# A change to a kernel

A Trainium2 kernel in raw Bass. Each change is traced through the code before it is run; then its result is given, and at the end why.

## The inputs

From the reference program:

~~~python
D_MODEL = 1024
BATCH = 1
SEQ = 1024
DEPTH = 1
DEC_BATCH = 8
DEC_SEQ = 4
PAST_LEN = 512
PAGE_SIZE = 128
CONV_W = D_MODEL // 4
POOL_W = D_MODEL // 4
N_HEADS = 8
HEAD_DIM = (D_MODEL - CONV_W - POOL_W) // N_HEADS
NSA_W = N_HEADS * HEAD_DIM
KV_HEADS = 2
GQA_GROUP = N_HEADS // KV_HEADS
KV_W = KV_HEADS * HEAD_DIM
CONV_WIDTH = 31
CONV_BUF = CONV_WIDTH - 1
POOL_WINDOWS = (2, 4, 8, 16)
POOL_GROUP_W = POOL_W // len(POOL_WINDOWS)
POOL_BUF = max(POOL_WINDOWS) - 1
CMP_STRIDE = 16
CMP_BLOCK = 2 * CMP_STRIDE
SLC_BLOCK = 64
SLC_TOPK = 16
WINDOW = 512
Q_BLOCK = 128
NUM_BUCKETS = 32
MAX_DISTANCE = 128
D_FF = -(-(8 * D_MODEL) // (3 * 256)) * 256
EPS = 1e-6
NEG = -1e30
FORCE = 1e4
OFF_POOL = 2 * CONV_W
OFF_Q = OFF_POOL + POOL_W
OFF_KV = OFF_Q + NSA_W
OFF_GATE = OFF_KV + 6 * KV_W
IN_W = OFF_GATE + 3 * N_HEADS
kernel_name = 'hybrid_conv_pool_nsa_decoder_step'
~~~

The reference program's inputs, by name, type and shape:

~~~text
x_prompt: float32 [1, 1024, 1024]
x_sample: float32 [8, 4, 1024]
cache_cmp_kv: float32 [1, 40, 128, 2, 2, 64]
cache_slc_kv: float32 [1, 40, 128, 2, 2, 64]
cache_win_kv: float32 [1, 8, 512, 2, 2, 64]
state_conv: float32 [1, 8, 30, 256]
state_pool: float32 [1, 8, 15, 256]
page_table: int32 [8, 4]
rel_bias: float32 [32, 8]
norm1: float32 [1, 1024]
w_in: float32 [1, 1024, 2072]
conv_dw: float32 [1, 31, 256]
conv_b: float32 [1, 256]
conv_ln_g: float32 [1, 256]
conv_ln_b: float32 [1, 256]
pool_w: float32 [1, 4, 64, 64]
pool_scale: float32 [1, 256]
cmp_pe_k: float32 [1, 32, 64]
cmp_wk: float32 [1, 32, 64, 64]
cmp_pe_v: float32 [1, 32, 64]
cmp_wv: float32 [1, 32, 64, 64]
w_out: float32 [1, 1024, 1024]
norm2: float32 [1, 1024]
w_gu: float32 [1, 1024, 5632]
w_down: float32 [1, 2816, 1024]
final_norm: float32 [1024]
~~~

## The kernel

This version passes the check below. Parts that the changes do not touch are left out, as marked.

~~~python
import math
from contextlib import ExitStack
import numpy as np
import concourse.bass as bass
from concourse import mybir
F32 = mybir.dt.float32
F32R = mybir.dt.float32r
I32 = mybir.dt.int32
ALU = mybir.AluOpType
ACT = mybir.ActivationFunctionType
AX = mybir.AxisListType.X
P = 128
D = 1024
T = 1024
NB, NS = 8, 4
TS = NB * NS
TT = T + TS
NT = T // P
KD = D // P
PAST, PAGE = 512, 128
NPG = PAST // PAGE
CONV_W, POOL_W, NH, HD, KVH = 256, 256, 8, 64, 2
GQ = NH // KVH
CW, CB = 31, 30
PB = 15
# ... lines 26 to 30 left out
KF = DFF // P
EPS, NEG = 1e-6, -1e30
OFF_POOL, OFF_Q = 2 * CONV_W, 2 * CONV_W + POOL_W
OFF_KV = OFF_Q + NH * HD
KVC = 6 * KVH * HD
KVG = KVC + 3 * NH
IN_W = OFF_KV + KVG
NCH = TT // 3
GE, UE = CB + NS, PB + NS
# ... lines 40 to 42 left out
FT = 2
NF = KF // FT
NLOOP = (NF - 3) // 2
WB = KD
WGU, WDN = 2 * FT, KD
# ... lines 48 to 50 left out
C_ID, C_OH, C_MN, C_MW, C_MC = 0, 128, 416, 480, 484
C_GM, C_VA, C_IW, C_FX, C_SEL, C_END = 612, 636, 637, 639, 669, 925
CMPN = 15
KC_L = NB * PAST + TT
KC_N = KC_L // STRIDE - 1
# ... lines 56 to 100 left out
def tile_rows(i):
    return P if i < NT else TS
SJOBS = [(G, br) for G in range(2) for br in range(3)]
NSJ = len(SJOBS)
# ... lines 105 to 108 left out
    cols = [(c, min(P, w - c)) for c in range(0, w, P)]
    return [cols[k:k + 4] for k in range(0, len(cols), 4)]
BOTH = 2
ORDER = [(0, 1), (0, 2), (BOTH, 0), (1, 1), (1, 2)]
# ... lines 113 to 138 left out
JOBS = [x for _, _, jobs, _ in steps() for x in jobs]
JOB = {x: k for k, x in enumerate(JOBS)}
NJ = len(JOBS)
LASTJOB = {n: k for k, (n, _) in enumerate(JOBS)}
def score_places():
    places, last, at = [], [0] * 4, 0
# ... lines 145 to 157 left out
U_Q, U_K, U_V, U_G = 6, 10, 14, 16
# ... lines 159 to 166 left out
            keys += [("P", j, k) for k in range(len(s_groups(j)))]
# ... lines 168 to 194 left out
def build(nc, A, out):
    ctx = ExitStack()
    with ctx:
        def sem(name):
            return ctx.enter_context(nc.semaphore(name))
        def at(name, shape, offset, dt=F32):
            return nc.alloc_sbuf_tensor_at(name, shape, dt, offset=offset)
# ... lines 202 to 205 left out
        bank = [t[:, 512 * k:512 * k + 512] for t in (psA, psB, psC, psD) for k in range(2)]
        scores = [psA, psB]
        cpk = at("cpk", [P, C_END], 16512)
        avg = at("avg", [P, P], 20224)
        featT = at("featT", [P, KD, TT], 20736)
        gB = at("gB", [P, D], 54528)
        small = at("small", [P, 64], 58624)
        nmax = at("nmax", [P, 4], 58880)
        mhalf, epsc = small[:, 0:1], small[:, 1:2]
        stat, ms, rstd = small[:, 2:11], small[:, 11:20], small[:, 20:29]
# ... lines 216 to 220 left out
        ident = cpk[:, C_ID:C_ID + P]
        M_Q, M_K, M_C, M_Z, M_S, M_L = 58912, 75808, 84256, 92704, 121376, 125952
# ... lines 223 to 303 left out
                wide[:, pj - 2, b, :].rearrange("p (n c) -> p n c", n=NPG)
        fH = at("fH", [P, KD, TT], M_Q, F32R)
        fL = at("fL", [P, KD, TT], M_Z, F32R)
# ... lines 307 to 323 stand in the diff
            "tri_in table_mm table_ev stab_mm stab_ev fvec_ev fvec_out btab_in tsel_done prep "
            "sq_done ms_done rstd_done xn_done turn_x evac_xa evac_xd state_turn state_ev "
            "z_mm zH_done zL_done sig_done glu_done uq_ev kv_ev kvt_mm kvt_a kvt_d perm_done valid_done last_out "
            "dve pool pairsum pool_d conv_done mean_mm yc_done sq2_done var_mm std_done norm_done silu_in lin_done "
# ... lines 328 to 340 stand in the diff
            if key in DRAINED_D:
                eng.wait_ge(s["turn_drain_d"], DRAINED_D[key])
            else:
                eng.wait_ge(s["turn_drain"], DRAINED_A[key])
        def z_order(m):
            return (1, 2, 0) if m == U_V + 1 else (0, 1, 2)
# ... lines 347 to 358 left out
        def ffn_order(eng, gu, dn):
            gu(0, WB)
            gu(1, WB + WGU)
            at = WB + 2 * WGU
            with eng.Fori(0, NLOOP) as t:
                for x in range(2):
                    w = t * (2 * (WGU + WDN)) + (at + (WGU + WDN) * x)
                    dn(t * 2 + x, w)
                    gu(t * 2 + (x + 2), w + WDN)
            f = 2 * NLOOP
            at += f * (WGU + WDN)
            dn(f, at)
            gu(f + 2, at + WDN)
            dn(f + 1, at + WDN + WGU)
            dn(f + 2, at + 2 * WDN + WGU)
        @block.sync
        def _(sp):
            def load_x(dst, i):
                n = tile_rows(i)
                src = A["x_prompt"][0, P * i:P * i + P, :] if i < NT else A["x_sample"].rearrange("b t d -> (b t) d")
                return sp.dma_start(dst[0:n, :], src)
# ... lines 380 to 458 left out
            def load_pages(pj):
# ... lines 460 to 462 left out
                for b in range(4):
# ... lines 464 to 470 left out
                    else:
                        sp.dma_start(slot[:, :, :], A["cache_win_kv"][0, 4 * G + b].rearrange(
# ... lines 473 to 478 left out
            sp.wait_ge(s["score_mm"], NSJ + NJ)
            def raw(w, par):
# ... lines 481 to 492 stand in the diff
                             ).then_inc(s[f"raw_in{m % 2}"], 16)
                for g in range(KVH):
# ... lines 495 to 503 stand in the diff
            def load_dn(f, w):
                for m in range(KD):
# ... lines 506 to 518 stand in the diff
        @block.tensor
        def _(pe):
            def turn_tile(dst, src, n):
                return pe.transpose(dst, src, ident[0:n, 0:n])
            def turn_norm(xs, done, filled, eva, evd, between):
                for i in range(NT + 1):
                    n = tile_rows(i)
                    pe.wait_ge(s[done], i + 1)
                    if i >= 2:
                        pe.wait_ge(s[eva], i - 1)
                        pe.wait_ge(s[evd], i - 1)
                    for k in range(KD):
                        b = bank[4 + 2 * (i % 2) + k // 4]
                        mm = turn_tile(b[:, P * (k % 4):P * (k % 4) + n], xs[i % 2][0:n, P * k:P * k + P], n)
                    mm.then_inc(s[filled], 1)
                    between(i)
            def tables():
# ... lines 536 to 538 left out
                for c in range(CMPN):
                    at = -(CBLK - 1) - STRIDE * (c - 8) - DLO
                    mm = pe.matmul(bank[1][:, NH * c:NH * c + NH], distt[:, at:at + P], rbias, start=True, stop=True)
                mm.then_inc(s["table_mm"], 1)
            def states():
# ... lines 544 to 550 left out
                for c in range(2):
                    mm = turn_tile(bank[7][:, 120 * c:120 * c + 120], stin[0:120, 2, P * c:P * c + P], 120)
                mm.then_inc(s["state_turn"], 1)
# ... lines 554 to 558 left out
            def z_chunk(m, n):
                c0, w = chunks[n]
                if n == 0 and m == U_V + 1:
                    pe.wait_ge(s["std_done"], 1)
                for k in range(KD):
                    for wt, mv in ((zH, xH), (zH, xL), (zL, xH)):
                        mm = pe.matmul(bank[3 * (m % 2) + n][:, 0:w], wt[:, m % 2, k, :], mv[:, k, c0:c0 + w],
# ... lines 566 to 754 left out
            def p_score(n, r):
# ... lines 756 to 761 left out
                else:
# ... lines 763 to 767 left out
                    for c in range(0, w, half_w):
                        cols = slice(k0 + c, k0 + c + half_w)
                        pe.matmul(sc[:, c:c + half_w], qS[:, g, r, :], kH[:, br - 1, g, cols], start=True, stop=False)
                        mm = pe.matmul(sc[:, c:c + half_w], qS[:, g, r, :], kL[:, br - 1, g, cols], start=False, stop=True)
                mm.then_inc(s["score_mm"], 1)
            def p_values(n, x):
# ... lines 774 to 777 left out
                if br == 0:
                    mm = pe.matmul(o, vcBD, pt, start=False, stop=False)
                else:
                    first = x == 0 and (g, br) == ORDER[0]
                    if first and i == 0:
                        pe.wait_ge(s["v_pad"], 4)
                    elif first:
                        pe.wait_ge(s["o_ev"], i)
                    kt = x if br == 1 else i + 1 - g_width(n) // P + x
                    vc = 256 * br + P * g
                    mm = pe.matmul(o, kvtok[:, kt, vc:vc + P], pt, start=first,
                                   stop=((g, br) == ORDER[-1] and x == len(g_tiles(n)) - 1))
                mm.then_inc(s["probT_used"], 1)
# ... lines 791 to 806 left out
            def unit_chunk(par, nk, mH, mL, n, ready):
                at, cw = chunks[n]
                for k in range(nk):
                    ready(n, k)
                    for wt, mv in ((wH, mH), (wH, mL), (wL, mH)):
                        mm = pe.matmul(bank[3 * par + n][:, 0:cw], wt[:, par, k, :], mv[:, k, at:at + cw],
                                       start=(k == 0 and mv is mH and wt is wH), stop=(k == nk - 1 and wt is wL))
                if n == 2:
                    mm.then_inc(s["unit_mm"], 1)
            def unit(w, par, nk, mH, mL, free, ready=lambda n, k: None):
                pe.wait_ge(s["wL_done"], w + 1)
# ... lines 818 to 865 stand in the diff
                last = not isinstance(f, int) or f < NF - 1
                pe.wait_ge(s["aL_done"], (f + 1) * (3 * FT))
                par = dn_par[0] % 2
                dn_par[0] += 1
                for m in range(KD):
                    if m >= 2 or not last:
                        D_ = f * KD + (m - 2)
# ... lines 873 to 889 stand in the diff
                sc_.wait_ge(s[f"z_in{m % 3}"], 32 * (m // 3 + 1))
                if m >= 2:
                    sc_.wait_ge(s["z_mm"], 3 * (m - 1))
                w = P if m < U_G else 3 * NH
                sc_.copy(zH[:, m % 2, :, 0:w], zraw[:, m % 3, :, 0:w]).then_inc(s["zH_done"], 1)
            def evac_x(p):
                n = tile_rows(p)
                sc_.wait_ge(s["turn_x"], p + 1)
                for hf in range(2):
# ... lines 899 to 916 left out
            for m in range(NU):
# ... lines 918 to 920 left out
                for x, n in enumerate(z_order(m)):
                    c0, w = chunks[n]
# ... lines 923 to 936 left out
                    elif m < U_G:
                        if m == U_V and n == 0:
                            sc_.wait_ge(s["fvec_out"], 16)
                        dst = (keysC, keysT, valsT)[(m - U_K) // 2][:, (m - U_K) % 2]
# ... lines 941 to 1054 left out
            def p_exp(n, r):
# ... lines 1056 to 1073 left out
                sc_.activation(prob(n, r)[:, 0:w], p_scores(n, r)[:, 0:w], ACT.Exp,
                               bias=nmax[:, job % 4:job % 4 + 1], scale=-1.0, accum_out=psums[q % 4][:, r:r + 1]).then_inc(s["exp_done"], 1)
            def out_tile(i):
                sc_.wait_ge(s["probT_used"], OUT_AFTER[i] + 1)
                sc_.copy(featT[:, 4:8, P * i:P * i + P], bank[6].rearrange("p (r t) -> p r t", r=GQ)
                         ).then_inc(s["o_ev"], 1)
            def round_w(w, par, nk):
                sc_.wait_ge(s[f"raw_in{par}"], half(w, par) * 48 + 48)
                if not (isinstance(w, int) and w < 2):
                    sc_.wait_ge(s["unit_mm"], w - 1)
                sc_.copy(wH[:, par, 0:nk, :], wraw[:, par, 0:nk, :]).then_inc(s["wH_done"], 1)
            late_exp = []
            for _, _, jobs, tiles in steps():
# ... lines 1087 to 1089 left out
                for n, x in tiles:
# ... lines 1091 to 1098 left out
                    else:
                        nturn[0] += 1
                    for o, last in OUT_AFTER.items():
# ... lines 1102 to 1115 stand in the diff
                    sc_.wait_ge(s["o_ev"], NT)
                sc_.copy(fH[:, k, :], featT[:, k, :]).then_inc(s["mixH_done"], 1)
# ... lines 1118 to 1141 stand in the diff
                for x in range(2 * FT):
# ... lines 1143 to 1154 stand in the diff
                            sc_.copy(aH[:, par, x // 2, at:at + cw], hid[:, n, :]).then_inc(s["aH_done"], 1)
            def dn(f, w):
                for m in range(KD):
                    if m < KD - 1:
                        round_w(w + (m + 1), (m + 1) % 2, FT)
                    elif not isinstance(f, int) or f < NF - 3 + 1:
                        round_w(w + KD, 0, KD)
                    elif f < NF - 1:
# ... lines 1163 to 1171 stand in the diff
            def link(op):
                chain[0] += 1
                op.then_inc(s["dve"], 1)
                dve.wait_ge(s["dve"], chain[0])
            dve.memset(mhalf, -0.5)
            dve.memset(epsc, EPS)
            dve.memset(avg[:, :], 1.0 / CONV_W)
            dve.memset(rbias[32:33, :], 1.0).then_inc(s["prep"], 1)
            def tables():
                dve.wait_ge(s["table_mm"], 1)
                dve.tensor_scalar(fvec, bank[0][0:NH, 0:BAND], -1.0, None, ALU.mult).then_inc(s["fvec_ev"], 1)
# ... lines 1183 to 1194 left out
            def states():
                dve.wait_ge(s["state_turn"], 1)
                for c in range(2):
                    for k in range(2):
                        dst = smp(glu[:, c, :], CB + T, GE, 0, CB)[:, 4 * k:4 * k + 4]
# ... lines 1200 to 1206 left out
            def norm(xs, outs, sq_, ms_, rs_, xn_, filled, evd, gain, base, free, between=lambda i: None, ahead=0):
                for i in range(-ahead, NT + 3):
                    a = i + ahead
                    if a <= NT:
                        dve.wait_ge(s[sq_], base + a + 1)
                        n = tile_rows(a)
                        dve.tensor_scalar(ms[0:n, a:a + 1], stat[0:n, a:a + 1], 1.0 / D, EPS, ALU.mult, ALU.add
                                          ).then_inc(s[ms_], 1)
                    if i < 0:
                        continue
                    n = tile_rows(i)
                    if i >= 2 and filled:
                        p, n1 = i - 2, tile_rows(i - 2)
                        dve.wait_ge(s[filled], p + 1)
                        if callable(evd):
                            evd(p)
                        else:
                            dve.tensor_copy(featT[:, 4:8, P * p:P * p + n1],
                                            bank[5 + 2 * (p % 2)].rearrange("p (k t) -> p k t", k=4)[:, :, 0:n1]
                                            ).then_inc(s[evd], 1)
                    if i <= NT:
                        dve.wait_ge(s[rs_], base + i + 1)
                        if i == 0:
                            dve.wait_ge(s[gain], 16)
                        free(i)
                        dve.scalar_tensor_tensor(out=outs[i % len(outs)][0:n, :], in0=xs(i)[0:n, :], scalar=rstd[0:n, i:i + 1],
                                                 in1=gB[0:n, :], op0=ALU.mult, op1=ALU.mult).then_inc(s[xn_], 1)
                    between(i)
# ... lines 1235 to 1242 left out
            def rest_z(m):
                dve.wait_ge(s["zH_done"], m + 1)
                w = P if m < U_G else 3 * NH
                dve.tensor_tensor(zL[:, m % 2, :, 0:w], zraw[:, m % 3, :, 0:w], zH[:, m % 2, :, 0:w].bitcast(F32), ALU.subtract
                                  ).then_inc(s["zL_done"], 1)
# ... lines 1248 to 1303 left out
            for x, (c, k) in enumerate(taps):
                if x % 6 == 5 and nextz <= U_V:
                    rest_z(nextz)
                    nextz += 1
                    if nextz in (10, 12):
                        pooled(nextz // 2 - 5)
                tap(c, k)
# ... lines 1311 to 1316 stand in the diff
                    y, b, o = ybuf[:, c, c0:c0 + w], bank[(6, 7, 3)[n]][:, 0:w], yc[:, c, c0:c0 + w]
                    if c0 == T:
                        y = smp(ybuf[:, c, :], CB + T, GE, 0, NS)
# ... lines 1320 to 1326 stand in the diff
            for c in range(2):
                dve.tensor_tensor(yc[:, c, :], yc[:, c, :], ystd, ALU.mult).then_inc(s["norm_done"], 1)
            rest_z(U_G)
            for i in range(NT + 1):
                n = tile_rows(i)
                dve.wait_ge(s["kvt_mm"], i + 1)
                dve.tensor_copy(kvtok[0:n, i, 4 * P:KVG], bank[6 + i % 2][0:n, 0:2 * P + 3 * NH]).then_inc(s["kvt_d"], 1)
            for kv, dst in ((0, ckT), (1, cvT)):
# ... lines 1335 to 1444 left out
            def group_weights(n):
# ... lines 1446 to 1448 left out
                dve.wait_ge(s["exp_done"], NSJ + LASTJOB[n] + 1)
                if q >= 4:
                    dve.wait_ge(s["scaled"], GQ * (q - 3))
                dve.reciprocal(rc, psums[q % 4]).then_inc(s["sum_read"], 1)
                dve.wait_ge(s["sum_read"], q + 1)
                c = KVC + NH * br + GQ * g
                dve.tensor_tensor(rc, rc, kvtok[:, i, c:c + GQ], ALU.mult).then_inc(s["rec_done"], 1)
                dve.wait_ge(s["rec_done"], q + 1)
            def weigh_head(n, r):
                p = prob(n, r)[:, 0:g_width(n)]
                dve.tensor_scalar(p, p, precs[DENSE[n] % 4][:, r:r + 1], None, ALU.mult).then_inc(s["scaled"], 1)
# ... lines 1460 to 1464 left out
            def link2(op):
                chain[0] += 1
                op.then_inc(s["dve"], 1)
                dve.wait_ge(s["dve"], chain[0])
            def rest_w(w, par, nk):
                dve.wait_ge(s["wH_done"], w + 1)
                dve.tensor_tensor(wL[:, par, 0:nk, :], wraw[:, par, 0:nk, :], wH[:, par, 0:nk, :].bitcast(F32), ALU.subtract
                                  ).then_inc(s["wL_done"], 1)
            for q, r, jobs, tiles in steps():
# ... lines 1474 to 1483 left out
                if r == 3 and rider(q) is not None:
                    c_scale(rider(q))
                for n, x in tiles:
                    if ("t", n, x) in DRAINED_D:
# ... lines 1488 to 1526 stand in the diff
                for x in range(2 * FT):
# ... lines 1528 to 1539 stand in the diff
                            n = y - 1
                            at, cw = chunks[n]
                            dve.wait_ge(s["aH_done"], F * 3 + (n + 1))
                            dve.tensor_tensor(aL[:, par, x // 2, at:at + cw], hid[:, n, :],
                                              aH[:, par, x // 2, at:at + cw].bitcast(F32), ALU.subtract).then_inc(s["aL_done"], 1)
            def dn(f, w):
                for m in range(KD):
                    if m < KD - 1:
                        rest_w(w + (m + 1), (m + 1) % 2, FT)
                    elif not isinstance(f, int) or f < NF - 3 + 1:
                        rest_w(w + KD, 0, KD)
# ... lines 1551 to 1557 stand in the diff
                        y = yT[:, m, at:at + cw]
# ... lines 1559 to 1569 stand in the diff
            def store(dst, src_):
                nst[0] += 1
                pool.dma_start(dst, src_).then_inc(s["stores"], 16)
# ... lines 1573 to 1577 left out
            def rstds(ms_, rs_, base):
                pool.wait_ge(s["prep"], 1)
                for i in range(NT + 1):
                    n = tile_rows(i)
                    pool.wait_ge(s[ms_], base + i + 1)
                    pool.tensor_tensor(rstd[0:n, i:i + 1], ms[0:n, i:i + 1], mhalf[0:n, :], ALU.pow).then_inc(s[rs_], 1)
# ... lines 1584 to 1595 left out
            pool.dma_start(scratch.ap(), fvec[:, None, :].to_broadcast([NH, P, BAND])).then_inc(s["fvec_out"], 16)
# ... lines 1597 to 1670 left out
            def in_turn(op):
                count[0] += 1
                op.then_inc(s["pool"], 1)
                pool.wait_ge(s["pool"], count[0])
            def split_keys(i):
                cols = slice(P * i, P * i + P)
# ... lines 1677 to 1686 left out
                pool.engine_nop().then_inc(s["k_split"], 1)
            def split_queries(i, g):
                gp, other = slice(HD * g, HD * g + HD), slice(HD * (1 - g), HD * (1 - g) + HD)
                q = qT[gp, :, P * i:P * i + P]
                if i:
                    pool.wait_ge(s["score_mm"], NSJ + LASTJOB[GROUPS.index((i - 1, g, 2))] + 1)
                in_turn(pool.tensor_copy(qS[gp, g, :, :], q))
                in_turn(pool.tensor_tensor(qS[other, g, :, :], q, qS[gp, g, :, :].bitcast(F32), ALU.subtract))
                pool.engine_nop().then_inc(s["q_split"], 1)
# ... lines 1696 to 1698 left out
            for n, (i, g, br) in enumerate(GROUPS):
                if g == 0 and br == 1 and i + 1 < NT:
                    pool.wait_ge(s["score_mm"], NSJ + LASTJOB[n] + 1)
                if (g, br) == (0, 1) and i + 1 < NT:
                    split_keys(i + 1)
                elif (g, br) == (0, 2):
                    if i + 1 < NT:
# ... lines 1706 to 1716 stand in the diff
_INS = ["x_prompt", "x_sample", "cache_cmp_kv", "cache_slc_kv", "cache_win_kv", "state_conv", "state_pool",
        "page_table", "rel_bias", "norm1", "w_in", "conv_dw", "conv_b", "conv_ln_g", "conv_ln_b", "pool_w",
        "pool_scale", "cmp_pe_k", "cmp_wk", "cmp_pe_v", "cmp_wv", "w_out", "norm2", "w_gu", "w_down", "final_norm"]
_KVR = KVH * HD * 2
_OUTS = [("y_prompt", (1, T, D), None), ("y_sample", (NB, NS, D), None),
         ("new_cmp_prompt", (T, _KVR), (1, 1, T, 2, KVH, HD)), ("new_slc_prompt", (T, _KVR), (1, 1, T, 2, KVH, HD)),
         ("new_win_prompt", (WINDOW, _KVR), (1, 1, WINDOW, 2, KVH, HD)),
         ("new_conv_prompt", (CB, CONV_W), (1, 1, CB, CONV_W)), ("new_pool_prompt", (PB, POOL_W), (1, 1, PB, POOL_W)),
         ("new_cmp_sample", (TS, _KVR), (1, NB, NS, 2, KVH, HD)), ("new_slc_sample", (TS, _KVR), (1, NB, NS, 2, KVH, HD)),
# ... lines 1726 to 1728 left out
def kernel(**inputs):
# ... lines 1730 to 1734 left out
    feed, A = {}, {}
    for n, a in arrays.items():
        feed[f"in_{n}"] = a
        A[n] = nc.dram_tensor(f"in_{n}", a.shape, mybir.dt.from_np(a.dtype), kind="ExternalInput").ap()
# ... lines 1739 to 1742 left out
~~~

## The check

Each version is built for the chip and then run in the instruction-level simulator with its race detector on. The run must end, and the outputs must be finite and agree with the reference within bounds. A version can fail by a data race, a semaphore race, a deadlock, NaN or inf, wrong values, a read of memory that it has not written, or a refusal by the build. The simulator fills memory that was never written with NaN and refuses most reads of bytes that still belong to an earlier tile.

## Change 1, to the kernel above

~~~diff
--- before.py
+++ after.py
@@ -307,17 +307,21 @@
         wraw = at("wraw", [P, 2, KD, P], 126496)
         wH = at("wH", [P, 2, KD, P], 134688, F32R)
         wL = at("wL", [P, 2, KD, P], 142880, F32R)
-        xt = at("xt", [P, NT + 1, D], 151072)
-        hid = at("hid", [P, 3, NCH], 187936)
-        backT = at("backT", [P, 2, TT], 192160)
-        xn2 = at("xn2", [P, 2, D], 200608)
-        aH = at("aH", [P, 2, FT, TT], 192160, F32R)
-        aL = at("aL", [P, 2, FT, TT], 209056, F32R)
+        xs = [at("xs0", [P, NT + 1, P], 151072), at("xs1", [P, NT + 1, P], 223264)]
+        gH = at("gH", [P, KD, TT], 155680, F32R)
+        gL = at("gL", [P, KD, TT], 189472, F32R)
+        accA = at("accA", [P, 768], 17024)
+        accB = at("accB", [P, TT - 768], 227872)
+        sqs = at("sqs", [P, 2, 384], 54528)
+        gain2 = at("gain2", [P, KD], 57600)
+        rstdB = at("rstdB", [P, TT], 58912)
+        hid = at("hid", [P, 3, NCH], 63136)
+        aH = at("aH", [P, 2, FT, TT], 67360, F32R)
+        aL = at("aL", [P, 2, FT, TT], 84256, F32R)
         yT = featT
-        yflat2 = yT[:, :, :].rearrange("p k t -> p (k t)")
-        yo = [yflat2[:, D * i:D * i + D] for i in range(NT)] + [hid[:, :, :].rearrange("p a b -> p (a b)")[:, 0:D]]
-        aH_sq = yT[:, 0, 0:D]
-        sqb = wraw[:, 1].rearrange("p k n -> p (k n)")
+        xo = at("xo", [P, NT + 1, D], 151072)
+        accf = at("accf", [P, (NT + 1) * P], 189472)
+        sqt = at("sqt", [P, 2, TT], 194080)
         scratch = nc.dram_tensor("bias_scratch", [NH, P, BAND], F32, kind="Internal")
         names = (
             "const_in pack_in table_in table4_in gain_in x_in0 x_in1 x_in2 x_in3 x_in4 x_in5 x_in6 x_in7 x_in8 state_in z_in0 z_in1 z_in2 chan_in poolw_in "
@@ -328,13 +332,17 @@
             "mix_done pool_mm newcols_done last_turn last_ev stores pzero "
             "late_zero turn_fill turn_drain page_in0 page_in1 page_in2 page_in3 cmpw_in0 cmpw_in1 cmpw_in2 cmpw_used cmp_ev posr_in "
             "gate_mm gate_ev qbd_done score_mm score_in exp_done sum_read cmp_scaled turn_drain_d probT_used keys_used out_done rec_done scaled o_ev v_pad k_split q_split prob_zero "
-            "x2_in mixH_done mixL_done raw_in0 raw_in1 wH_done wL_done unit_mm back_ev back_turn x_add "
-            "sq3 ms3 rstd3 xn3 turn3 evac3a evac3d silu_done hid_done aH_done aL_done y_add gain2_in gain3_in "
-            "y_done y_out").split()
+            "x2_in0 x2_in1 x_pad mixH_done mixL_done raw_in0 raw_in1 wH_done wL_done unit_mm third_mm out_ev rest_ev "
+            "acc_done moment_mm sd_done inv_done t_done silu_done up_scaled hid_done aH_done aL_done y_add gain2_in gain3_in "
+            "back_turn x_add sq_y accf_done sum_turn ms3 rstd3 y_done_d y_done_a y_out").split()
         s = {n: sem(n) for n in names}
         cpage = [sem(f"cmp_page{b}") for b in range(NB)]
         block = ctx.enter_context(nc.Block())
         chunks = [(NCH * n, NCH) for n in range(3)]
+        tchunks = [(0, 384), (384, 384), (768, TT - 768)]
+        def acc(n):
+            at, w = tchunks[n]
+            return accA[:, at:at + w] if n < 2 else accB[:, :]
         lnchunks = [(0, 512), (512, 512), (T, TS)]
         POOL_BANKS = ((3, 4, 5), (6, 7, 0))
         def wait_drained(eng, key):
@@ -481,12 +489,21 @@
                 if not (isinstance(w, int) and w < 2):
                     sp.wait_ge(s["wL_done"], w - 1)
                 return wraw[:, par]
+            def load_xs(m):
+                cols = slice(P * m, P * m + P)
+                if m < 2:
+                    sp.wait_ge(s["x_pad"], m + 1)
+                else:
+                    sp.wait_ge(s["unit_mm"], m - 1)
+                sp.dma_start(xs[m % 2][:, 0:NT, :], A["x_prompt"][0, :, cols].rearrange("(i p) n -> p i n", p=P)
+                             ).then_inc(s[f"x2_in{m % 2}"], 16)
+                sp.dma_start(xs[m % 2][0:TS, NT, :], A["x_sample"].rearrange("b t d -> (b t) d")[:, cols]
+                             ).then_inc(s[f"x2_in{m % 2}"], 16)
             for m in range(KD):
-                if m == 2:
-                    sp.wait_ge(s["o_ev"], NT)
-                    for i in range(NT + 1):
-                        load_x(xt[:, i, :], i).then_inc(s["x2_in"], 16)
-                    sp.dma_start(gB[:, :], A["norm2"].to_broadcast([P, D])).then_inc(s["gain2_in"], 16)
+                if m == 0:
+                    load_xs(0)
+                    with nc.allow_non_contiguous_dma(reason="per-channel gain"):
+                        sp.dma_start(gain2[:, :], A["norm2"][0].rearrange("(k p) -> p k", p=P)).then_inc(s["gain2_in"], 16)
                 slot = raw(m, m % 2)
                 cols = slice(P * m, P * m + P)
                 sp.dma_start(slot[:, 0:4, :], A["w_out"][0, 0:512, cols].rearrange("(k p) n -> p k n", p=P)
@@ -495,9 +512,15 @@
                     rows = 512 + GQ * HD * g
                     sp.dma_start(slot[HD * g:HD * g + HD, 4:8, :], A["w_out"][0, rows:rows + GQ * HD, cols].rearrange(
                         "(r d) n -> d r n", d=HD)).then_inc(s[f"raw_in{m % 2}"], 16)
+                if m >= 1:
+                    load_xs(m)
             w_gu = A["w_gu"][0].rearrange("(k p) n -> p k n", p=P)
             w_dn = A["w_down"][0].rearrange("(k p) n -> p k n", p=P)
             def load_gu(f, w):
+                if isinstance(f, int) and f == 1:
+                    sp.wait_ge(s["acc_done"], 1)
+                    sp.wait_ge(s["rest_ev"], 3 * KD)
+                    sp.dma_start(gB[:, :], A["final_norm"][None, :].to_broadcast([P, D])).then_inc(s["gain3_in"], 16)
                 for x in range(2 * FT):
                     c = (x % 2) * DFF + P * (x // 2)
                     sp.dma_start(raw(w + x, x % 2), w_gu[:, :, bass.ds(f * (FT * P) + c, P)]).then_inc(s[f"raw_in{x % 2}"], 48)
@@ -506,13 +529,11 @@
                     sp.dma_start(raw(w + m, m % 2)[:, 0:FT, :], w_dn[:, bass.ds(f * FT, FT), P * m:P * m + P]
                                  ).then_inc(s[f"raw_in{m % 2}"], 48)
             ffn_order(sp, load_gu, load_dn)
-            sp.wait_ge(s["xn3"], NT + 1)
-            sp.dma_start(gB[:, :], A["final_norm"][None, :].to_broadcast([P, D])).then_inc(s["gain3_in"], 16)
             for i in range(NT + 1):
-                sp.wait_ge(s["y_done"], i + 1)
+                sp.wait_ge(s["y_done_a" if i % 2 else "y_done_d"], i // 2 + 1)
                 n = tile_rows(i)
                 dst = out["y_prompt"][0, P * i:P * i + P, :] if i < NT else out["y_sample"].rearrange("b t d -> (b t) d")
-                sp.dma_start(dst, yo[i][0:n, :]).then_inc(s["y_out"], 16)
+                sp.dma_start(dst, xo[0:n, i, :]).then_inc(s["y_out"], 16)
             sp.wait_ge(s["y_out"], 16 * (NT + 1))
             sp.wait_ge(s["stores"], 16 * STORES)
             sp.wait_ge(s["last_out"], 16 * LASTS)
@@ -818,48 +839,62 @@
                 for n in range(3):
                     free(n)
                     unit_chunk(par, nk, mH, mL, n, ready)
-            def turn_back(u0, srcT, m):
-                for q in range(3):
-                    u = u0 + q
-                    if u >= 2:
-                        pe.wait_ge(s["x_add"], u - 1)
+            def out_unit(m):
+                par = m % 2
+                pe.wait_ge(s["wL_done"], m + 1)
+                pe.wait_ge(s[f"x2_in{par}"], 32 * (m // 2 + 1))
+                for n, (c0, cw) in enumerate(tchunks):
+                    if m >= 2:
+                        pe.wait_ge(s["out_ev"], 3 * (m - 2) + n + 1)
+                        pe.wait_ge(s["rest_ev"], 3 * (m - 2) + n + 1)
+                    b = bank[3 * par + n]
                     for x in range(3):
-                        i = 3 * q + x
-                        n = tile_rows(i)
-                        mm = turn_tile(bank[6 + q0[0] % 2][0:n, P * x:P * x + P], srcT[:, P * i:P * i + n], P)
-                    q0[0] += 1
-                    mm.then_inc(s["back_turn"], 1)
-            q0 = [0]
+                        pe.matmul(b[:, P * x:P * x + P], xs[par][:, 3 * n + x, :], ident, start=(x == 0), stop=False,
+                                  is_transpose=True)
+                    for k in range(KD):
+                        if m == n == 0:
+                            pe.wait_ge(s["mixL_done"], k + 1)
+                        for wt, mv in ((wH, fH), (wH, fL), (wL, fH)):
+                            mm = pe.matmul(b[:, 0:cw], wt[:, par, k, :], mv[:, k, c0:c0 + cw], start=False,
+                                           stop=(k == KD - 1 and wt is wL))
+                    mm.then_inc(s["third_mm" if n < 2 else "unit_mm"], 1)
             pe.wait_ge(s["exp_done"], NSJ + NJ)
-            for m in range(KD + 1):
-                if m < KD:
-                    unit(m, m % 2, KD, fH, fL, lambda n: pe.wait_ge(s["back_ev"], m - 1) if m >= 2 and n == 0 else None,
-                         lambda n, k: pe.wait_ge(s["mixL_done"], k + 1) if m == n == 0 else None)
-                if m >= 1:
-                    pe.wait_ge(s["back_ev"], m)
-                    turn_back(3 * (m - 1), backT[:, (m - 1) % 2, :], m - 1)
-            def gate_between(i):
-                for n, after in ((0, 4), (1, 7), (2, 8)):
-                    if i == after:
-                        pe.wait_ge(s["wL_done"], WB + 1)
-                        pe.wait_ge(s["evac3d"], 3 * n + 3)
-                        unit_chunk(0, KD, fH, fL, n, lambda n, k: None)
-            turn_norm([xn2[:, 0, :], xn2[:, 1, :]], "xn3", "turn3", "evac3a", "evac3d", gate_between)
+            for m in range(KD):
+                out_unit(m)
+            def moments():
+                pe.wait_ge(s["acc_done"], 1)
+                pe.wait_ge(s["out_ev"], 3 * KD)
+                pe.wait_ge(s["rest_ev"], 3 * KD)
+                for n, (c0, cw) in enumerate(tchunks):
+                    pe.matmul(bank[(6, 7, 5)[n]][:, 0:cw], avg[:, :], acc(n), start=True, stop=True).then_inc(s["moment_mm"], 1)
+            def first_gu():
+                pe.wait_ge(s["wL_done"], WB + 1)
+                for n in range(3):
+                    pe.wait_ge(s["out_ev"], 3 * (KD - 2) + n + 1)
+                    pe.wait_ge(s["rest_ev"], 3 * (KD - 2) + n + 1)
+                    unit_chunk(0, KD, gH, gL, n, lambda n, k: pe.wait_ge(s["rest_ev"], 3 * (KD - 1) + n + 1)
+                               if k == KD - 1 else None)
+                    if n == 1:
+                        moments()
             def gu(f, w):
                 for x in range(2 * FT):
                     if isinstance(f, int) and f == x == 0:
+                        first_gu()
                         continue
                     F = f * FT + x // 2
                     if x % 2 == 0:
-                        free = lambda n: pe.wait_ge(s["silu_done"], F * 3 + (n - 2)) if x == 2 else before(f, 6, n)
+                        free = lambda n: pe.wait_ge(s["t_done"], F * 3 + (n - 2)) if x == 2 else before(f, 6, n)
                     else:
                         free = lambda n: pe.wait_ge(s["hid_done"], F * 3 + (n - 2)) if x == 3 else before(f, 7, n)
-                    unit(w + x, x % 2, KD, fH, fL, free)
+                    unit(w + x, x % 2, KD, gH, gL, free)
             def before(f, m, n):
                 if isinstance(f, int) and f == 0:
-                    return
-                if isinstance(f, int) and f == 1:
-                    pe.wait_ge(s["silu_done" if m == 6 else "hid_done"], 3 * (FT - 1) + n + 1)
+                    pe.wait_ge(s["out_ev"], 3 * (KD - 1) + n + 1)
+                    pe.wait_ge(s["rest_ev"], 3 * (KD - 1) + n + 1)
+                    if n == 2:
+                        pe.wait_ge(s["sd_done"], 3)
+                elif isinstance(f, int) and f == 1:
+                    pe.wait_ge(s["t_done" if m == 6 else "hid_done"], 3 * (FT - 1) + n + 1)
                 else:
                     pe.wait_ge(s["y_add"], ((f - 2) * KD + m) * 3 + (n + 2))
             def dn(f, w):
@@ -873,17 +908,31 @@
                         free = lambda n: pe.wait_ge(s["y_add"], D_ * 3 + (n + 2))
                     else:
                         F = f * FT + (2 * FT - 1)
-                        free = lambda n: pe.wait_ge(s["silu_done" if m == 0 else "hid_done"], F * 3 + (n + 1))
+                        free = lambda n: pe.wait_ge(s["t_done" if m == 0 else "hid_done"], F * 3 + (n + 1))
                     unit(w + m, m % 2, FT, aH[:, par], aL[:, par], free)
                     if isinstance(f, int) and f == NF - 1 and m >= 2:
                         turn_y(m - 2)
             def turn_y(m):
                 pe.wait_ge(s["y_add"], 3 * (KD * (NF - 1) + m + 1) + 1)
-                turn_back(3 * (KD + m), yT[:, m, :], m)
+                for q in range(3):
+                    u = 3 * m + q
+                    if u >= 2:
+                        pe.wait_ge(s["x_add"], u - 1)
+                    for x in range(3):
+                        i = 3 * q + x
+                        n = tile_rows(i)
+                        mm = turn_tile(bank[6 + u % 2][0:n, P * x:P * x + P], yT[:, m, P * i:P * i + n], P)
+                    mm.then_inc(s["back_turn"], 1)
             dn_par = [0]
             ffn_order(pe, gu, dn)
             turn_y(KD - 2)
             turn_y(KD - 1)
+            for n in range(3):
+                pe.wait_ge(s["accf_done"], KD + n - 1)
+                for x in range(3):
+                    i = 3 * n + x
+                    mm = turn_tile(bank[n][:, P * x:P * x + P], accf[:, P * i:P * i + P], P)
+                mm.then_inc(s["sum_turn"], 1)
         @block.scalar
         def _(sc_):
             def round_z(m):
@@ -1102,14 +1151,6 @@
                         if last == pu - 2:
                             out_tile(o)
             out_tile(NT - 1)
-            def square(base, i):
-                n = tile_rows(i)
-                at = (NT + 1) * (base - 1) + i
-                if at:
-                    sc_.wait_ge(s["sq3"], at)
-                sc_.activation(sqb2[base - 1][0:n, :], xt[0:n, i, :], ACT.Square, accum_out=stat[0:n, i:i + 1]
-                               ).then_inc(s["sq3"], 1)
-            sqb2 = [aH_sq, sqb]
             sc_.wait_ge(s["stores"], 16 * STORES)
             for k in range(KD):
                 if k == 4:
@@ -1118,24 +1159,17 @@
             for m in range(KD):
                 if m >= 1:
                     round_w(m + 1, (m + 1) % 2, KD)
-                sc_.wait_ge(s["unit_mm"], m + 1)
-                if m >= 2:
-                    sc_.wait_ge(s["back_turn"], 3 * (m - 1))
-                for n, (at, w) in enumerate(chunks):
-                    op = sc_.copy(backT[:, m % 2, at:at + w], bank[3 * (m % 2) + n][:, 0:w])
-                op.then_inc(s["back_ev"], 1)
-            sc_.wait_ge(s["x_add"], 3 * KD)
-            square(1, 0)
-            square(1, 1)
-            for i in range(NT + 1):
-                n = tile_rows(i)
-                if i + 2 <= NT:
-                    square(1, i + 2)
-                sc_.wait_ge(s["turn3"], i + 1)
-                for hf in range(2):
-                    op = sc_.copy(fH[:, 4 * hf:4 * hf + 4, P * i:P * i + n],
-                                  bank[4 + 2 * (i % 2) + hf].rearrange("p (k t) -> p k t", k=4)[:, :, 0:n])
-                op.then_inc(s["evac3a"], 1)
+                if m == 0:
+                    sc_.wait_ge(s["mixL_done"], KD)
+                    sc_.wait_ge(s["gain2_in"], 16)
+                for n, (at, w) in enumerate(tchunks):
+                    if n < 2:
+                        sc_.wait_ge(s["third_mm"], 2 * m + n + 1)
+                    else:
+                        sc_.wait_ge(s["unit_mm"], m + 1)
+                    b = bank[3 * (m % 2) + n][:, 0:w]
+                    sc_.activation(gH[:, m, at:at + w], b, ACT.Copy, scale=gain2[:, m:m + 1])
+                    sc_.copy(yT[:, m, at:at + w], b).then_inc(s["out_ev"], 1)
             def gu(f, w):
                 par = gu_par[0] % 2
                 gu_par[0] += 1
@@ -1143,12 +1177,15 @@
                     F = f * FT + x // 2
                     nxt_dn = x == 2 * FT - 1 and not (isinstance(f, int) and f == 0)
                     round_w(w + (x + 1), (x + 1) % 2, FT if nxt_dn else KD)
-                    sc_.wait_ge(s["unit_mm"], w + (x + 1))
+                    if isinstance(f, int) and f == x == 0:
+                        for n, (at, cw) in enumerate(tchunks):
+                            sc_.wait_ge(s["moment_mm"], n + 1)
+                            sc_.activation(rstdB[:, at:at + cw], bank[(6, 7, 5)[n]][:, 0:cw], ACT.Sqrt, bias=epsc,
+                                           scale=CONV_W / D).then_inc(s["sd_done"], 1)
                     for n in range(3):
                         if x % 2 == 0:
-                            if not (isinstance(f, int) and f == 0 and x == 0):
-                                sc_.wait_ge(s["aL_done"], F * 3 + (n - 2))
-                            sc_.activation(hid[:, n, :], bank[n][:, 0:NCH], ACT.Silu).then_inc(s["silu_done"], 1)
+                            sc_.wait_ge(s["t_done"], F * 3 + (n + 1))
+                            sc_.activation(hid[:, n, :], hid[:, n, :], ACT.Silu).then_inc(s["silu_done"], 1)
                         else:
                             sc_.wait_ge(s["hid_done"], F * 3 + (n + 1))
                             at, cw = chunks[n]
@@ -1163,9 +1200,21 @@
                         round_w(w + KD, 0, FT)
             gu_par = [0]
             ffn_order(sc_, gu, dn)
-            sc_.wait_ge(s["x_add"], 6 * KD)
-            for i in range(NT + 1):
-                square(2, i)
+            base = 3 * KD * (NF - 1) + 1
+            for m in range(KD - 1):
+                sc_.wait_ge(s["y_add"], base + 3 * (m + 1))
+                if m >= 2:
+                    sc_.wait_ge(s["accf_done"], m - 1)
+                sc_.activation(sqt[:, m % 2, :], yT[:, m, :], ACT.Square).then_inc(s["sq_y"], 1)
+            m = KD - 1
+            sc_.wait_ge(s["accf_done"], m - 2)
+            for n, (at, cw) in enumerate(tchunks):
+                sc_.wait_ge(s["y_add"], base + 3 * m + min(n + 2, 3))
+                sc_.activation(sqt[:, m % 2, at:at + cw], yT[:, m, at:at + cw], ACT.Square).then_inc(s["sq_y"], 1)
+            sc_.wait_ge(s["x_add"], 3 * KD)
+            for i in range(1, NT, 2):
+                sc_.wait_ge(s["rstd3"], i // 3 + 1)
+                sc_.activation(xo[:, i, :], xo[:, i, :], ACT.Copy, scale=rstd[:, i:i + 1]).then_inc(s["y_done_a"], 1)
         @block.vector
         def _(dve):
             chain = [0]
@@ -1311,6 +1360,7 @@
             assert nextz == U_V
             dve.wait_ge(s["dve"], chain[0])
             dve.engine_nop().then_inc(s["conv_done"], 1)
+            rest_z(U_V)
             dve.wait_ge(s["mean_mm"], 1)
             for n, (c0, w) in enumerate(lnchunks):
                 for c in range(2):
@@ -1320,7 +1370,6 @@
                         b, o = (v.rearrange("p (b t) -> p b t", t=NS) for v in (b, o))
                     op = dve.tensor_tensor(o, y, b, ALU.subtract)
             op.then_inc(s["yc_done"], 1)
-            rest_z(U_V)
             rest_z(U_V + 1)
             dve.wait_ge(s["std_done"], 1)
             link(dve.reciprocal(ystd, ystd))
@@ -1488,39 +1537,31 @@
                         turn_copy(("t", n, x))
             for w in range(2):
                 rest_w(w, w, KD)
-            def add_back(u0, m, par):
+            def scale_back(m):
                 cols = slice(P * m, P * m + P)
                 for q in range(3):
-                    dve.wait_ge(s["back_turn"], u0 + q + 1)
-                    b = bank[6 + (u0 + q) % 2].rearrange("p (x n) -> p x n", n=P)
+                    dve.wait_ge(s["back_turn"], 3 * m + q + 1)
+                    b = bank[6 + (3 * m + q) % 2].rearrange("p (x n) -> p x n", n=P)
                     k = 3 if q < 2 else 2
-                    x = xt[:, 3 * q:3 * q + k, cols]
-                    op = dve.tensor_tensor(x, x, b[:, 0:k], ALU.add)
+                    op = dve.tensor_tensor(xo[:, 3 * q:3 * q + k, cols], b[:, 0:k],
+                                           gB[:, cols][:, None, :].to_broadcast([P, k, P]), ALU.mult)
                     if q == 2:
-                        op = dve.tensor_tensor(xt[0:TS, NT, cols], xt[0:TS, NT, cols], b[0:TS, 2], ALU.add)
+                        op = dve.tensor_tensor(xo[0:TS, NT, cols], b[0:TS, 2], gB[0:TS, cols], ALU.mult)
                     op.then_inc(s["x_add"], 1)
             for k in range(KD):
                 dve.wait_ge(s["mixH_done"], k + 1)
                 dve.tensor_tensor(fL[:, k, :], featT[:, k, :], fH[:, k, :].bitcast(F32), ALU.subtract
                                   ).then_inc(s["mixL_done"], 1)
-            dve.wait_ge(s["x2_in"], 16 * (NT + 1))
-            for m in range(KD + 1):
-                rest_w_at = m + 1
-                if 1 <= m < KD:
-                    rest_w(rest_w_at, rest_w_at % 2, KD)
+            dve.wait_ge(s["gain2_in"], 16)
+            for m in range(KD):
                 if m >= 1:
-                    add_back(3 * (m - 1), m - 1, 0)
-            dve.wait_ge(s["x_add"], 3 * KD)
-            def rest_norm(i):
-                n = tile_rows(i)
-                dve.wait_ge(s["evac3a"], i + 1)
-                for hf in range(2):
-                    o = (slice(None), slice(4 * hf, 4 * hf + 4), slice(P * i, P * i + n))
-                    op = dve.tensor_tensor(fL[o], bank[4 + 2 * (i % 2) + hf].rearrange("p (k t) -> p k t", k=4)[:, :, 0:n],
-                                           fH[o].bitcast(F32), ALU.subtract)
-                op.then_inc(s["evac3d"], 1)
-            norm(lambda i: xt[:, i, :], [xn2[:, 0, :], xn2[:, 1, :]], "sq3", "ms3", "rstd3", "xn3", "turn3", rest_norm,
-                 "gain2_in", 0, lambda i: dve.wait_ge(s["turn3"], i - 1) if i >= 2 else None)
+                    rest_w(m + 1, (m + 1) % 2, KD)
+                for n, (c0, cw) in enumerate(tchunks):
+                    dve.wait_ge(s["out_ev"], 3 * m + n + 1)
+                    o = gH[:, m, c0:c0 + cw]
+                    dve.scalar_tensor_tensor(out=gL[:, m, c0:c0 + cw], in0=bank[3 * (m % 2) + n][:, 0:cw],
+                                             scalar=gain2[:, m:m + 1], in1=o.bitcast(F32), op0=ALU.mult,
+                                             op1=ALU.subtract).then_inc(s["rest_ev"], 1)
             def gu(f, w):
                 par = gu_par[0] % 2
                 gu_par[0] += 1
@@ -1528,12 +1569,22 @@
                     F = f * FT + x // 2
                     nxt_dn = x == 2 * FT - 1 and not (isinstance(f, int) and f == 0)
                     rest_w(w + (x + 1), (x + 1) % 2, FT if nxt_dn else KD)
+                    if isinstance(f, int) and f == x == 0:
+                        for n, (c0, cw) in enumerate(tchunks):
+                            dve.wait_ge(s["sd_done"], n + 1)
+                            dve.reciprocal(rstdB[:, c0:c0 + cw], rstdB[:, c0:c0 + cw]).then_inc(s["inv_done"], 1)
+                        dve.wait_ge(s["inv_done"], 3)
+                    dve.wait_ge(s["unit_mm"], w + (x + 1))
                     if x % 2 == 0:
+                        for n, (c0, cw) in enumerate(chunks):
+                            if not (isinstance(f, int) and f == x == 0):
+                                dve.wait_ge(s["aL_done"], F * 3 + (n - 2))
+                            dve.tensor_tensor(hid[:, n, :], bank[n][:, 0:NCH], rstdB[:, c0:c0 + cw], ALU.mult
+                                              ).then_inc(s["t_done"], 1)
                         continue
-                    dve.wait_ge(s["unit_mm"], w + (x + 1))
                     for y in range(4):
                         if y < 3:
-                            dve.wait_ge(s["silu_done"], F * 3 + (y + 1))
+                            dve.wait_ge(s["up_scaled"], F * 3 + (y + 1))
                             dve.tensor_tensor(hid[:, y, :], bank[3 + y][:, 0:NCH], hid[:, y, :], ALU.mult
                                               ).then_inc(s["hid_done"], 1)
                         if y >= 1:
@@ -1551,7 +1602,9 @@
                     elif f < NF - 1:
                         rest_w(w + KD, 0, FT)
                     if isinstance(f, int) and f == NF - 1 and m >= 2:
-                        add_back(3 * (KD + m - 2), m - 2, 0)
+                        if m == 2:
+                            dve.wait_ge(s["gain3_in"], 16)
+                        scale_back(m - 2)
                     dve.wait_ge(s["unit_mm"], w + (m + 1))
                     dve.wait_ge(s["y_add"], (f * KD + m) * 3 + 1)
                     for n, (at, cw) in enumerate(chunks):
@@ -1559,11 +1612,19 @@
                         dve.tensor_tensor(y, y, bank[3 * (m % 2) + n][:, 0:cw], ALU.add).then_inc(s["y_add"], 1)
             gu_par = [0]
             ffn_order(dve, gu, dn)
-            add_back(3 * (2 * KD - 2), KD - 2, 0)
-            add_back(3 * (2 * KD - 1), KD - 1, 0)
-            dve.wait_ge(s["x_add"], 6 * KD)
-            norm(lambda i: xt[:, i, :], yo, "sq3", "ms3", "rstd3", "y_done", None, None, "gain3_in", NT + 1,
-                 lambda i: None, ahead=1)
+            scale_back(KD - 2)
+            scale_back(KD - 1)
+            for n in range(3):
+                t = slice(3 * n, 3 * n + 3)
+                dve.wait_ge(s["sum_turn"], n + 1)
+                link2(dve.tensor_reduce(stat[:, t], bank[n][:, 0:3 * P].rearrange("p (x n) -> p x n", n=P), AX, ALU.add))
+                dve.tensor_scalar(ms[:, t], stat[:, t], 1.0 / D, EPS, ALU.mult, ALU.add).then_inc(s["ms3"], 1)
+            dve.wait_ge(s["x_add"], 3 * KD)
+            for i in range(0, NT + 1, 2):
+                n = tile_rows(i)
+                dve.wait_ge(s["rstd3"], i // 3 + 1)
+                dve.tensor_scalar(xo[0:n, i, :], xo[0:n, i, :], rstd[0:n, i:i + 1], None, ALU.mult
+                                  ).then_inc(s["y_done_d"], 1)
         @block.gpsimd
         def _(pool):
             nst = [0]
@@ -1706,11 +1767,44 @@
                         split_queries(i + 1, 0)
                 elif (g, br) == (1, 2) and i + 1 < NT:
                     split_queries(i + 1, 1)
-            rstds("ms3", "rstd3", 0)
-            pool.wait_ge(s["mixL_done"], KD)
-            pool.wait_ge(s["sq3"], NT + 1)
-            pool.memset(yT[:, :, :], 0.0).then_inc(s["y_add"], 1)
-            rstds("ms3", "rstd3", NT + 1)
+            pool.wait_ge(s["score_mm"], NSJ + NJ)
+            pool.memset(xs[0][:, NT, :], 0.0).then_inc(s["x_pad"], 1)
+            pool.wait_ge(s["o_ev"], NT)
+            pool.memset(xs[1][:, NT, :], 0.0).then_inc(s["x_pad"], 1)
+            for m in range(KD):
+                for n, (c0, cw) in enumerate(tchunks):
+                    pool.wait_ge(s["out_ev"], 3 * m + n + 1)
+                    y = yT[:, m, c0:c0 + cw]
+                    sq = acc(n) if m == 0 else sqs[:, n % 2, 0:cw]
+                    in_turn(pool.tensor_tensor(sq, y, y, ALU.mult))
+                    if m:
+                        in_turn(pool.tensor_tensor(acc(n), acc(n), sq, ALU.add))
+            pool.engine_nop().then_inc(s["acc_done"], 1)
+            pool.engine_nop().then_inc(s["y_add"], 1)
+            pool.wait_ge(s["inv_done"], 3)
+            def gu(f, w):
+                for x in range(FT):
+                    F = f * FT + x
+                    for n, (c0, cw) in enumerate(chunks):
+                        pool.wait_ge(s["silu_done"], F * 3 + (n + 1))
+                        pool.tensor_tensor(hid[:, n, :], hid[:, n, :], rstdB[:, c0:c0 + cw], ALU.mult
+                                           ).then_inc(s["up_scaled"], 1)
+            ffn_order(pool, gu, lambda f, w: None)
+            pool.wait_ge(s["unit_mm"], WB + NF * WGU + (NF - 2) * WDN)
+            pool.memset(accf[:, TT:], 0.0)
+            for m in range(1, KD - 1):
+                pool.wait_ge(s["sq_y"], m + 1)
+                first = sqt[:, 0, :] if m == 1 else accf[:, 0:TT]
+                pool.tensor_tensor(accf[:, 0:TT], first, sqt[:, m % 2, :], ALU.add).then_inc(s["accf_done"], 1)
+                pool.wait_ge(s["accf_done"], m)
+            for n, (c0, cw) in enumerate(tchunks):
+                pool.wait_ge(s["sq_y"], KD + n)
+                a = accf[:, c0:c0 + cw]
+                pool.tensor_tensor(a, a, sqt[:, (KD - 1) % 2, c0:c0 + cw], ALU.add).then_inc(s["accf_done"], 1)
+            for n in range(3):
+                t = slice(3 * n, 3 * n + 3)
+                pool.wait_ge(s["ms3"], n + 1)
+                pool.tensor_tensor(rstd[:, t], ms[:, t], mhalf.to_broadcast([P, 3]), ALU.pow).then_inc(s["rstd3"], 1)
 STORES = 3 + 4 + 1 + NB
 LASTS = 2 + 2 * NB
 NPHYS = 40
~~~

### Trace

1. Hunks in order.
 - Layout: xs0/xs1, gH/gL, accA/accB, sqs, gain2, rstdB, hid, aH/aL, xo, accf and sqt replace xt, backT and xn2.
 - Names: x2_in0/1, x_pad, third_mm, out_ev, rest_ev, t_done, up_scaled and others; tchunks and acc(n).
 - Sync: load_xs, the gain2 load, the final_norm load moved into load_gu(1), stores from xo.
 - PE: out_unit puts x in PSUM by transpose and accumulates w_out on it; moments, first_gu, new free waits, turn_y, accf transposes.
 - Scalar: gH/yT evacuation, sqrt into rstdB, silu in place on hid, final squares, odd output tiles.
 - Vector: rest_z(U_V) moves ahead of mean_mm; gL, reciprocal, t_done, scale_back, reductions, even tiles.
 - Pool: pads, acc, up_scaled, accf, rstd.

2. Addresses. xs0 is 151072..155680, gH ..189472, gL ..223264, xs1 ..227872, accB (288 fp32, 1152 bytes) ..229024. 224 KiB is 229376, so 352 bytes remain. accA is 17024..20096: it starts after ident (16512+512) and ends before avg at 20224. sqs is 54528..57600, gain2 57600..57632, inside gB. rstdB 58912..63136, hid ..67360, aH ..84256, aL ..101152, all inside old fH/fL. xo ends at 187936, accf is 189472..194080, sqt ends at 202528. Nothing live at the same time collides by size alone.

3. Is xs written before its readers, with the pad? Pool memsets `xs[0][:, NT, :]` after `score_mm`, and `xs[1]` after `o_ev` NT. load_xs(0) and (1) wait x_pad 1 and 2. Rows 32..127 of tile 8 stay zero, and later loads touch rows 0:TS only. For m=2, `unit_mm` 1 means unit 0 has read xs0, and PE then waits x2_in0 at 64 (two DMAs of 16 per use, four in all). m=7 waits unit_mm 6 and x2_in1 128. The older owner of 151072 is on left-out lines; no printed line contradicts the wait.

4. Could sync hang there? raw(0) and raw(1) are issued before load_xs(1) waits for o_ev, so the early rounding gets its weights. load_xs(m) needs unit m-2, whose weights were issued earlier. No cycle.

5. Does PSUM accumulate properly? In a bank, x=0 has start=True, x=1,2 start=False, then all weight matmuls start=False. The Trainium skill (PSUM) says start clears the bits of the whole bank, a write without it overwrites where the bit is clear, and an fp32 transpose sets its bits. So columns 0..383 hold x transposed and the weight products add. For n=2 the transposes write 384 columns and 288 are used. Values hold.

6. Bank reuse. m uses banks 3*(m%2)+n. Scalar reads a bank twice, increments out_ev; vector reads it after out_ev and increments rest_ev. PE at m=2,n=0 waits both at 1; at m=7,n=2 both at 18. Scalar is then in the next bank. third_mm is 2m+n+1, unit_mm m+1. No two engines share a bank. Banks 0..2 for the first unit are released by exp_done NSJ+NJ; m=1 follows mixL_done 8.

7. yT is featT: could scalar overwrite what vector still subtracts? `sc_.wait_ge(s["mixL_done"], KD)` closes it. gain2 is waited for by both engines. gH is written before out_ev, and vector reads it after. The final_norm load into gB waits acc_done and rest_ev 24, after all sqs and gain2 reads.

8. Norm. Pool sums squares per chunk with in_turn after each op. avg is 1/256 and the sqrt uses scale 256/1024, bias EPS, giving the mean over 1024. moments waits acc_done, out_ev 24, rest_ev 24, so bank 5 is free and fH is dead before rstdB lands on it. first_gu chunk n waits rest_ev 21+n+1 at k=7: 352(n+1) columns lie within 384(n+1). For k up to 6 rest_ev 18+n+1 covers them.

9. Circular wait at gu(0)? Vector does rest_w(9), then sd_done; scalar does round_w(9) with unit_mm 8, then moment_mm. Moments need neither. PE unit 9 waits sd_done 3 for n=2, which frees bank 5. Closed.

10. hid ring, F=0: vector t_done 1..3, scalar silu_done, pool up_scaled, vector hid_done, scalar aH_done, vector aL_done. F=1 waits aL_done 1..3 before rewriting hid. Mid F=10: t waits aL_done 28..30. Last F=21: aL_done 61..63. Scalar lost its direct unit_mm wait; does aH get overwritten under PE? round_w(w+x+1) waits unit_mm w+x, and for gu(f) that covers dn(f-2). Closed. Both rstdB readers wait inv_done 3. Pool operands are all SBUF.

11. PE frees. x=2: t_done F*3+n-2 is 1..3 for F=1. before(1,6) gives t_done 4..6. dn m=0 uses F=(f+1)*2+1, the preceding gate unit. The residual start `y_add` 1 comes after pool's last read of yT, and vector's first dn waits it. y_add indices keep base 1.

12. Tail. NF=11, and pool waits unit_mm 8+44+72=124, the count before dn(9), so gu(10) is done with gL. scalar's base is 241. sqt reuse: m=2 waits accf_done 1, m=6 waits 5, m=7 waits 5, the last read of slot 1. Pool's m=5 needs sq_y 6, already given. Final thirds read yT after y_add +2,+3,+3: 384 columns need two 352 chunks. sq_y ends at 10, accf_done at 9; PE waits 7, 8, 9. Columns 1056..1151 of accf are memset, so tile 8's unused rows give ms=EPS, finite.

13. Outputs. scale_back totals x_add 24, and both finishers wait 24. rstd3 i//3+1 matches groups of three. Even tiles give y_done_d up to 5, odd ones y_done_a up to 4, as sync waits. Banks 0..2 for the sums follow the m=6 adds by turn_y's y_add wait. gB is read after gain3_in.

14. Moved rest_z(U_V). It waits zH_done 15; round_z(14) waits z_mm 39, unit 12, which also frees zL slot 0. Could round_z(14) sit behind a scalar wait for yc_done? Scalar's order there is left out. Printed lines show no such dependence, and the old order let rest_z(15) run before std_done. Left open with small weight.

15. Forecast. No fault follows from the printed lines. The riskiest new access is the in-bank residual by transpose, closed by start at x=0 and the zero pad behind x_pad. Residual doubt lies in the unseen owner of xs0, builder acceptance of the transpose flag inside an accumulation group, and step 14. A pass is expected.

Verdict before the run: it passes the check (chance of passing: 77 in 100).

### Result

The version passed the check. It also gave the right result on a Trainium2 chip.

## Why change 1 passed

A near version deadlocked:

~~~text
DeadlockException: Deadlock detected!
simulate(): machine quiescent with 13 timeline(s) still parked — deadlock:
  Core 0: DVE waits for SP, SP waits for DVE.
  The program has branches, so an instruction said to be still to come may never run.
  Core 0: DVE is stuck at I-12468 (EventSemaphore, just before kernel.py:1545): gain3_in (Sem229) is 0 and must be >= 16. SP I-1199 (DMACopy, kernel.py:530) would add 16, but comes 3 instructions after I-1194, where SP is stuck.
[cut]
~~~

From that version to this one:

~~~diff
--- before.py
+++ after.py
@@ -518,4 +518,8 @@
             w_dn = A["w_down"][0].rearrange("(k p) n -> p k n", p=P)
             def load_gu(f, w):
+                if isinstance(f, int) and f == 1:
+                    sp.wait_ge(s["acc_done"], 1)
+                    sp.wait_ge(s["rest_ev"], 3 * KD)
+                    sp.dma_start(gB[:, :], A["final_norm"][None, :].to_broadcast([P, D])).then_inc(s["gain3_in"], 16)
                 for x in range(2 * FT):
                     c = (x % 2) * DFF + P * (x // 2)
@@ -526,7 +530,4 @@
                                  ).then_inc(s[f"raw_in{m % 2}"], 48)
             ffn_order(sp, load_gu, load_dn)
-            sp.wait_ge(s["acc_done"], 1)
-            sp.wait_ge(s["rest_ev"], 3 * KD)
-            sp.dma_start(gB[:, :], A["final_norm"][None, :].to_broadcast([P, D])).then_inc(s["gain3_in"], 16)
             for i in range(NT + 1):
                 sp.wait_ge(s["y_done_a" if i % 2 else "y_done_d"], i // 2 + 1)
~~~

The easiest place to break was the load of `final_norm` into `gB`. It must follow the last readers of the `sqs` and `gain2` bytes, yet arrive before vector's `scale_back(0)`, which runs inside the last down projection.

Units of `dn(10)` are numbered 132 to 139. At m = 2 vector has done `rest_w` of unit 135, so `wL_done` is 136, and then meets `dve.wait_ge(s["gain3_in"], 16)`. Sync's `raw` for unit 138 needs `wL_done` 137, which only vector's next `rest_w` gives.

In the near version the `gB` load stands after `ffn_order(sp, load_gu, load_dn)`, behind that wait. The message shows this ring: DVE sees `gain3_in` 0, and the DMA that would raise it, I-1199, comes after I-1194, where SP is stuck. I-1194 is likely the wait for unit 138; the message does not name its semaphore.

This version issues the load under `if isinstance(f, int) and f == 1:` in `load_gu`. Its waits, `acc_done` 1 and `rest_ev` 24, need only the output units 0 to 7 and weights already loaded, so sync passes. The rule comes from the code and the message: each queue runs in order, so a producer may not sit behind a wait that its consumer releases only after its own wait for that producer.

The trace in hindsight. The forecast was right. The recounted values hold: 352 spare bytes, `unit_mm` 124, base 241, `sq_y` 10, `accf_done` 9, `x_add` 24. Step 7 closes the overwrite side of the `gB` load. Its liveness side was never tested: step 13 says only "gB is read after gain3_in", and steps 4 and 9 look for other rings. The load's place ahead of the last weight waits is what mattered, so the pass rests partly on an unexamined point. Steps 3 and 14 leaned on left-out lines, the old owner of `xs0` and scalar's order near `rest_z(U_V)`. The result settles both, along with the builder's acceptance of `is_transpose` inside an accumulation group; the chip run gave right values too.

To carry over. When a load is moved on an in-order DMA-issuing queue, check both that its target's old readers are done and that no earlier wait on that queue needs progress that the engine waiting for the load makes only after that wait.
